# A change to a kernel

A Trainium2 kernel in raw Bass. Each change is traced through the code before it is run; then its result is given, and at the end why.

## The inputs

From the reference program:

~~~python
D_MODEL = 2048
BATCH = 1
SEQ = 256
DEPTH = 2
CHUNK = 64
N_EVEN = (DEPTH + 1) // 2
N_ODD = DEPTH // 2
POOL_WIDTH = D_MODEL // 2
POOL_WINDOWS = (2, 4, 8, 16)
POOL_GROUP = POOL_WIDTH // len(POOL_WINDOWS)
GLA_HEADS = 4
GLA_DV = (D_MODEL // 2) // GLA_HEADS
GLA_DK = GLA_DV // 2
GLA_GATE_RANK = 16
GLA_TAU = 16.0
OFF_Q = POOL_WIDTH
OFF_K = OFF_Q + GLA_HEADS * GLA_DK
OFF_V = OFF_K + GLA_HEADS * GLA_DK
OFF_R = OFF_V + GLA_HEADS * GLA_DV
OFF_LR = OFF_R + GLA_HEADS * GLA_DV
P_AB = OFF_LR + GLA_GATE_RANK
MIX_AB = POOL_WIDTH + GLA_HEADS * GLA_DV
ATT_HEADS = 16
ATT_HEAD_DIM = D_MODEL // ATT_HEADS
ATT_PAST_CHUNKS = 8
REL_CLIP = 256
FFN_DIM = 5504
CONV_WIDTH = 3
ALPHA = (2.0 * DEPTH) ** 0.25
BETA = (8.0 * DEPTH) ** -0.25
LN_EPS = 1e-5
kernel_name = "hybrid_pool_gla_chunkattn_deepnorm_adaln"
_drawn_inputs = setup_inputs
def setup_inputs(seed: int = 0) -> dict:
    key = jax.random.key(seed)
    ks = jax.random.split(key, 20)
    D = D_MODEL
    def nrm(k, shape, scale):
        return jax.random.normal(k, shape, jnp.float32) * scale
    return {
        "x": nrm(ks[0], (BATCH, SEQ, D), 1.0),
        "c": nrm(ks[1], (BATCH, D), 1.0),
        "w_ada": nrm(ks[2], (DEPTH, D, 6 * D), 0.2 * D ** -0.5),
        "b_ada": nrm(ks[3], (DEPTH, 6 * D), 0.01),
        "ln_g": 1.0 + nrm(ks[4], (DEPTH, 2, D), 0.02),
        "ln_b": nrm(ks[5], (DEPTH, 2, D), 0.02),
        "w_in_ab": nrm(ks[6], (N_EVEN, D, P_AB), D ** -0.5),
        "w_gate_lr": nrm(ks[7], (N_EVEN, GLA_GATE_RANK, GLA_HEADS * GLA_DK), GLA_GATE_RANK ** -0.5),
        "b_gate": nrm(ks[8], (N_EVEN, GLA_HEADS * GLA_DK), 0.1),
        "gla_norm_g": 1.0 + nrm(ks[9], (N_EVEN, GLA_HEADS * GLA_DV), 0.02),
        "w_pool": nrm(ks[10], (N_EVEN, len(POOL_WINDOWS), POOL_GROUP, POOL_GROUP), POOL_GROUP ** -0.5),
        "pool_scale": 1.0 + nrm(ks[11], (N_EVEN, POOL_WIDTH), 0.02),
        "w_out_ab": nrm(ks[12], (N_EVEN, MIX_AB, D), BETA * MIX_AB ** -0.5),
        "w_qkv": nrm(ks[13], (N_ODD, D, 3 * D), D ** -0.5),
        "rel_bias": nrm(ks[14], (N_ODD, ATT_HEADS, 2 * REL_CLIP + 1), 0.5),
        "w_o": nrm(ks[15], (N_ODD, D, D), BETA * D ** -0.5),
        "w_up": nrm(ks[16], (DEPTH, D, 2 * FFN_DIM), D ** -0.5),
        "conv_w": nrm(ks[17], (DEPTH, CONV_WIDTH, FFN_DIM), CONV_WIDTH ** -0.5),
        "conv_b": nrm(ks[18], (DEPTH, FFN_DIM), 0.02),
        "w_down": nrm(ks[19], (DEPTH, FFN_DIM, D), BETA * FFN_DIM ** -0.5),
    }
def setup_inputs(seed=0):
    import zlib
    import numpy as np
    out = dict(_drawn_inputs(seed))
    spreads = {}
    factors = {'b_ada': 5.477,
     'w_gate_lr': 3.425,
     'b_gate': 8.0,
     'gla_norm_g': 8.0,
     'pool_scale': 8.0,
     'conv_b': 8.0}
    for name, (base, spread) in spreads.items():
        noise = np.random.default_rng([zlib.crc32(name.encode()), seed]).standard_normal(out[name].shape)
        drawn = base * np.exp(spread * noise) if base else spread * noise
        out[name] = __import__('jax').numpy.asarray(drawn.astype(out[name].dtype))
    for name, factor in factors.items():
        out[name] = (out[name] * factor).astype(out[name].dtype)
    return out
~~~

## The kernel

This version passes the check below. Parts that the changes do not touch are left out, as marked.

~~~python
import concourse.bass as bass
from concourse import mybir
from contextlib import ExitStack
D = 2048
S = 256
P = 128
F = 5504
KT = D // P
NT = S // P
NCOL = 512
UNIT = 2048
CH = 64
# ... lines 13 to 15 left out
GH, GDV, GDK, GRANK, GTAU = 4, 256, 128, 16, 16.0
# ... lines 17 to 23 left out
DEPTH = 2
ALPHA = (2.0 * DEPTH) ** 0.25
EPS = 1e-5
FT = F // P
FT_A = 20
FT_B = FT - FT_A
# ... lines 30 to 33 left out
def plan():
    four = (4, 4, 4, 4)
    phases = []
    for layer in range(DEPTH):
        if layer % 2 == 0:
            phases += [(layer, "in", 8, four), (layer, "out", 4, four)]
        else:
            phases += [(layer, "qkv", 12, four), (layer, "o", 4, four)]
        phases += [(layer, "up_a", FT_A // 2, four), (layer, "down_a", 4, (4, 4, 4, 4, 2, 2)),
                   (layer, "up_b", FT_B // 2 + 1, four), (layer, "down_b", 4, (4, 4, 4, 4, 4, 3))]
# ... lines 44 to 56 left out
PART_SLOT = {IN_ORDER.index((c, 1)): n for n, c in enumerate(PART_CHUNKS)}
FULL_CHUNKS = [Q, K, R0, R1, P0, P1, V0, V1]
FULL_BANKS = {c: 2 * (n % 2) for n, c in enumerate(FULL_CHUNKS)}
FULL_SLOT = {IN_ORDER.index((c, 3)): n for n, c in enumerate(FULL_CHUNKS)}
# ... lines 61 to 65 left out
OUT_LAST = {IN_UNITS + OUT_ORDER.index((c, 3)): c for c in range(4)}
# ... lines 67 to 75 left out
UP_END = {UP_ORDER.index((c, 3)): c for c in range(3)}
UP_TOKEN = 3
# ... lines 78 to 80 left out
def up_t(layer, name, c):
    n = c - UP_TOKEN if name == "up_a" else c
    at = (FT_A // 2 - UP_TOKEN + FT_B // 2 + 1) * layer + n + (FT_A // 2 - UP_TOKEN if name == "up_b" else 0)
    return n, at, UP_ROUND[2 * n % 3], UP_ROUND[(2 * n + 1) % 3]
QKV_FIRST = [(c, j) for j in range(4) for c in (0, 1)]
QKV_UNITS, ATT_UNITS = 48, 64
QKV_COLS = [4 * s + g for g in range(4) for s in range(3)]
O_ORDER = [(0, 0), (0, 1), (0, 2), (1, 0), (1, 1), (1, 2), (0, 3), (1, 3)] + [(c, j) for c in (2, 3) for j in range(4)]
O_LAST = {c: QKV_UNITS + O_ORDER.index((c, 3)) for c in range(4)}
HEAD_SLOT = [12 * (h // 4) + 8 + (h % 4) * (2 if h < 12 else 1) for h in range(AH)]
SLOT_T = {a: h for h, a in enumerate(HEAD_SLOT)}
SLOT_S = {a + 1: h for h, a in enumerate(HEAD_SLOT)}
SLOT_PT = {a + 3: h for h, a in enumerate(HEAD_SLOT)}
SLOT_PV = {a + 4: h for h, a in enumerate(HEAD_SLOT)}
ADA_PAIRS = [(0, 0, g) for g in range(4)] + [(0, 2, n) for n in range(2)] + [(0, 3, g) for g in range(4)]
# ... lines 96 to 101 stand in the diff
    PH = plan()
    at = {}
    def fill(m, first, counts):
        left = [(m + k, r) for k in range(sum(counts) // KT) for r in range(KT)]
        for s, n in enumerate(counts):
            at[first + s] = at.get(first + s, []) + left[:n]
            left = left[n:]
        assert not left
    fill(1, -1, [4] * 4)
    fill(2, 3, [3, 3, 3, 3, 2, 2])
    fill(3, 9, [3, 3, 3, 3, 2, 2])
    fill(4, 15, [2, 2, 3, 2, 2, 3, 2, 2, 3, 2, 2, 3, 2, 2, 2, 1, 1, 1, 1, 2, 4, 4, 3, 3, 1, 3, 1, 3, 1, 1])
    first = PH[0, "up_a"]["unit"]
    fill(8, first - 4, [2, 2, 0, 0, 3, 3, 3, 3])
    fill(9, first + 4, [5, 5, 6])
    for m, layer in ((10, 0), (22, 1)):
        first = PH[layer, "up_a"]["unit"]
        fill(m, first + 16, [1, 2, 1] * 4)
        fill(m + 1, first + 28, [1, 2, 1] * 4)
    first = PH[0, "down_a"]["unit"] + 3
# ... lines 122 to 141 stand in the diff
    ACT = mybir.ActivationFunctionType
    AX = mybir.AxisListType
    PH = plan()
    ctx = ExitStack()
    with ctx:
        used = [2048]
        def region(size):
            at = used[0]
            used[0] += (size + 31) // 32 * 32
            return at
        def place(name, shape, at, dt=f32):
            return nc.alloc_sbuf_tensor_at(name, shape, dt, offset=at)
# ... lines 154 to 160 left out
        r_u = region(2 * KT * S * 4)
        uhl = place("u_hl", [P, KT, 2, S], r_u, f32r)
# ... lines 163 to 169 left out
        cols = place("cols", [P, n_cols], region(n_cols * 4))
        mod = place("mod", [P, DEPTH * 96], region(DEPTH * 96 * 4))
        ln_cols = place("ln_cols", [P, 2, KT], region(2 * KT * 4))
        silu_c = place("silu_c", [P, KT], region(KT * 4))
        small = place("small", [P, 192], region(192 * 4))
        assert used[0] <= 229368, used[0]
        xT = place("x_T", [P, KT, S], r_w + 32 * 1024)
# ... lines 177 to 182 left out
        xn_T = place("x_norm_T", [P, KT // 2, S], r_w + 35 * 1024)
# ... lines 184 to 191 left out
        sums_in = place("sums", [P, 2 * P], r_aux + 14 * 1024)
        w_lr = place("w_lr", [P, KT, GRANK], r_w + 32 * 1024)
# ... lines 194 to 206 left out
        w_lrh = place("w_lr_hi", [P, KT, GRANK], r_s + 10240, f32r)
        w_lrl = place("w_lr_lo", [P, KT, GRANK], r_s + 10240 + 1024, f32r)
# ... lines 209 to 215 left out
        ident, ones = cst(0), cst(1)
# ... lines 217 to 234 left out
        bank += [ctx.enter_context(nc.psum_tensor(f"bank{i}", [P, NCOL], f32)) for i in (6, 7)]
        T = bank[4:6]
        ada_p = bank[6]
        def att_o(h):
            return bank[7] if h < 12 else T[0]
        sems = {}
        def sem(name):
            if name not in sems:
                sems[name] = ctx.enter_context(nc.semaphore(name))
            return sems[name]
        w_loaded = [sem(f"w_loaded{i}") for i in range(RAW_SLOTS)]
        w_hi = sem("w_hi_done")
        w_lo = sem("w_lo_done")
        wh_used = sem("w_hi_used")
        w_used = sem("w_used")
        acc_free = sem("acc_free")
# ... lines 251 to 256 stand in the diff
            if m < 4:
                return r % ADA_FIRST, 2 * m + r // ADA_FIRST + 1
            return r % ADA_SLOTS, 8 + (m - 4) * (KT // ADA_SLOTS) + r // ADA_SLOTS + 1
        def ada_row_at(slot):
            return ada_w[:, slot, :] if slot < ADA_SLOTS else ada_more[:, slot - ADA_SLOTS, :]
        t_full = sem("t_full")
        t_free = sem("t_free")
        u32_done = sem("u32_done")
        u_hi_done = sem("u_hi_done")
        u_ready = sem("u_ready")
        U_FIRST, U_MIX, U_LN, U_ATT = 0, 8, {0: 16, 1: 24, 2: 48}, 32
# ... lines 268 to 274 left out
        h_bias = sem("hid_bias")
        h_tap = sem("hid_tap")
        h_conv = sem("hid_conv")
        h_gelu = sem("hid_gelu")
        h_mul = sem("hid_mul")
        h_hi = sem("hid_hi_done")
        h_lo = sem("hid_lo_done")
        y_half = sem("y_half")
        y_sum = sem("y_sum")
        y_done = sem("y_done")
        H0 = {"up_a": 0, "up_b": FT_A // 2}
# ... lines 286 to 292 stand in the diff
        def sum_bank(m):
            return T[1] if m in LATE_PAIRS else ada_p
        GATE_NO = {(0, 2): 1, (0, 5): 2, (1, 2): 3, (1, 5): 4}
        ROW_SRC = 15
        def evacuated(key, c):
            layer, name = key
            t = FT_A // 2 - UP_TOKEN + FT_B // 2 + 1
            less = t * layer
            if name in ("down_a", "up_b"):
                less += FT_A // 2 - UP_TOKEN
            if name == "down_b":
# ... lines 304 to 306 left out
        def unit_no(key, c, j):
            return PH[key]["unit"] + c * PH[key]["n"] + j
        @block.sync
        def _(sp):
            def load_row(m, r):
                layer, part, n = ADA_PAIRS[m]
                slot, _ = ada_slot(m, r)
                sp.wait_ge(a_step, m * KT + r + 1 + (0 if m < 4 else ADA_FIRST - ADA_SLOTS))
# ... lines 315 to 317 left out
            def load_unit(u, halves):
# ... lines 319 to 321 left out
                for s in range(-1, 3) if u == 3 else (u - RAW_SLOTS,) if u >= 7 else ():
                    for m, r in ADA_ROWS.get(s, ()):
# ... lines 324 to 328 left out
            def phase(key, lo, hi):
                layer, name = key
                ph = PH[key]
                first = [sum(ph["kts"][:j]) for j in range(ph["n"])]
# ... lines 333 to 340 left out
                for c in range(lo, hi):
                    for j in range(ph["n"]):
                        k = ph["kts"][j]
                        if name in ("up_a", "up_b"):
                            u = unit_no(key, c, j)
# ... lines 346 to 349 left out
                        else:
                            k0, half = base + first[j], (k + 1) // 2
                            load_unit(unit_no(key, c, j), lambda r: [
# ... lines 353 to 366 left out
            def mlp(layer, uses):
# ... lines 368 to 373 left out
                for j in range(2):
                    load_unit(unit_no((layer, "up_b"), 11, j), lambda r: [
# ... lines 376 to 382 left out
            sp.dma_start(rows[0:KT, ROW_SRC - 1, :], A["c"][0].rearrange("(r c) -> r c", c=P)
                         ).then_inc(sem("c_in"), 16)
            sp.dma_start(consts[:, :], A["consts"]).then_inc(sem("const_in"), 16)
            for r in range(KT):
# ... lines 387 to 391 left out
            for v in range(FRONT_UNITS):
# ... lines 393 to 407 left out
                if v == 20:
                    sp.wait_ge(a_step, A0 + 4 * KT)
                    sp.dma_start(sums_in[:, :], A["sums"]).then_inc(sem("pool_in"), 16)
# ... lines 411 to 417 left out
            sp.wait_ge(a_sum, SUM_NO[16, 0] + 1)
# ... lines 419 to 421 left out
            for v in range(ATT_UNITS):
                if v < QKV_UNITS:
                    c, j = QKV_FIRST[v] if v < 8 else (v // 4, v % 4)
                    load_quarter(ATT_U + v, w_q, QKV_COLS[c], j)
                else:
                    load_quarter(ATT_U + v, w_o, *O_ORDER[v - QKV_UNITS])
# ... lines 428 to 432 left out
                    gate_load(1, 2, 12)
                if v == 56:
                    sp.wait_ge(sem("att_max"), AH)
                    ln_load(2)
            mlp(1, 16)
            ln_load(3)
            out_v = out[0].rearrange("(t p) n -> p t n", p=P)
            for n in range(4):
                sp.wait_ge(sem("ln_affine"), 13 + n)
                sp.dma_start(out_v[:, :, n * NCOL:(n + 1) * NCOL], x[:, :, n * NCOL:(n + 1) * NCOL]
                             ).then_inc(sem("out_done"), 16)
# ... lines 444 to 449 stand in the diff
                    act.wait_ge(wh_used, u - 1)
                    act.wait_ge(w_lo, u + (RAW_SLOTS - 1))
                nc.scalar.activation(whi[:, u % HL_SLOTS, 0:width], raw[:, u % RAW_SLOTS, 0:width], ACT.Copy
                                     ).then_inc(w_hi, 1)
            def steps(key, lo, hi, mid=None, more=True):
                ph = PH[key]
# ... lines 456 to 461 stand in the diff
                            g_lower(*key, c)
                        hi_unit(unit_no(key, c, j), ph["kts"][j] * NCOL if j < own else UNIT)
                        if j == 2 and mid:
                            mid(c)
                    if key[1] in ("up_a", "up_b"):
                        a_lower(*key, c)
            def g_lower(layer, name, c):
                n, at, b, _ = up_t(layer, name, c)
                nf = 1 if name == "up_b" and c == 11 else 2
                act.wait_ge(g_full, at + 1)
                nc.scalar.activation(g_sum[:, 0:nf, :], pair[b // 2][:, 0:nf, S:2 * S], ACT.Copy).then_inc(g_low, 1)
            def a_lower(layer, name, c):
                n, at, _, b = up_t(layer, name, c)
                nf = 1 if name == "up_b" and c == 11 else 2
                act.wait_ge(w_used, unit_no((layer, name), c, 2 if nf == 1 else 4))
                nc.scalar.activation(a_sum_t[:, 0:nf, :], pair[b // 2][:, 0:nf, S:2 * S], ACT.Copy).then_inc(a_low, 1)
            def hid_out(key):
                def tail(c):
                    b = UP_BANKS[c]
                    act.wait_ge(w_used, PH[key]["unit"] + UP_ORDER.index((c, 3)) + 1)
                    for t in range(NT):
                        ins = nc.scalar.activation(g_tok[:, t, :], bank[b + t][:, :], ACT.Copy)
# ... lines 484 to 488 left out
            nc.scalar.activation(silu_c[:, :], bank[2][:, 0:KT], ACT.Silu).then_inc(sem("silu_c"), 1)
            def x_piece(v):
                act.wait_ge(sem("xT_full"), v + 1)
                nc.scalar.activation(xT[:, 2 * v:2 * v + 2, :], bank[7].rearrange("p (k s) -> p k s", k=2), ACT.Copy
                                     ).then_inc(sem("xT_out"), 1)
            def u_piece(v):
                act.wait_ge(a_out, 2 + SUM_NO[v // 2, 0])
                act.wait_ge(sem("xT_out"), v + 1)
                for k in range(2):
                    kt = 2 * v + k
                    ins = nc.scalar.activation(uhi[:, kt, :], xT[:, kt, :], ACT.Identity,
                                               scale=mod[:, kt + KT:kt + KT + 1], bias=mod[:, kt:kt + 1])
                ins.then_inc(u_hi_done, 1)
            def mix_piece(v, src, col):
                act.wait_ge(t_full, T_MIX + v + 1)
                act.wait_ge(u_ready, U_MIX + v + 1)
                for k in range(2):
                    ins = nc.scalar.activation(u32[:, v % 2, k * S:(k + 1) * S], src[:, k * S:(k + 1) * S],
                                               ACT.Identity, scale=cols[:, col + k:col + k + 1])
                ins.then_inc(t_free, 1)
                act.wait_ge(t_free, 2 + T_MIX + v + 1)
                nc.scalar.activation(uhi[:, 2 * v:2 * v + 2, :], u32[:, v % 2, :].rearrange("p (k s) -> p k s", k=2),
                                     ACT.Copy).then_inc(u_hi_done, 1)
            for v in range(2):
                x_piece(v)
            hi_unit(0)
            hi_unit(1)
# ... lines 516 to 521 stand in the diff
                    for v in (2, 3):
                        u_piece(v)
                hi_unit(s + 2)
                if s in PART_SLOT:
                    n = PART_SLOT[s]
                    c = PART_CHUNKS[n]
                    act.wait_ge(w_used, s + 1)
                    for t in range(NT):
                        ins = nc.scalar.activation(z[:, t, c * NCOL:(c + 1) * NCOL], bank[PART_BANKS[c] + t][:, :],
                                                   ACT.Copy)
                    ins.then_inc(sem("z_part"), 1)
                if s in (7, 10):
# ... lines 534 to 538 left out
                if s == 11:
                    act.wait_ge(sem("lr_in"), 16)
                    nc.scalar.activation(w_lrh[:, :, :], w_lr[:, :, :], ACT.Copy).then_inc(sem("lr_hi"), 1)
                if s == LR_SLOT + 1:
                    act.wait_ge(sem("lr_one"), 1)
                    act.wait_ge(sem("lr"), 1)
                    nc.scalar.activation(lrT[0:GRANK, :], bank[7][0:GRANK, 0:S], ACT.Copy).then_inc(sem("lr_out"), 1)
                if s == GATE_SLOT:
# ... lines 547 to 551 left out
                    nc.scalar.activation(kdec[:, :, :], kdec[:, :, :], ACT.Exp, scale=-1.0).then_inc(sem("ls"), 1)
                    act.wait_ge(sem("ls"), 2)
                    nc.scalar.activation(kdec[:, :, :], kdec[:, :, :], ACT.Ln, bias=1.0).then_inc(sem("ls"), 1)
                if s in HEAD_S1:
# ... lines 556 to 558 left out
                    nc.scalar.activation(kiT[:, h, :], T[0][:, 0:S], ACT.Exp, scale=-1.0)
# ... lines 560 to 567 left out
                for g in POOL_MEAN.get(s, ()):
                    act.wait_ge(sem("pool_T"), g + 1)
                    nc.scalar.activation(dT[:, g % 2], T[g % 2].rearrange("p (k s) -> p k s", k=2), ACT.Copy
# ... lines 571 to 576 left out
                if s == 35:
                    act.wait_ge(sem("gla_rs"), 1)
                    for h in range(GH):
                        for t in range(NT):
                            o = z[:, t, OFF_Q + h * GDV:OFF_Q + (h + 1) * GDV]
                            ins = nc.scalar.activation(o, o, ACT.Copy, scale=grs[:, t * GH + h:t * GH + h + 1])
# ... lines 583 to 588 left out
            def ln_piece(s, v):
                act.wait_ge(t_full, T_LN[s] + v + 1)
                act.wait_ge(u_ready, U_LN[s] + v + 1)
                for k in range(2):
                    kt = 2 * v + k
                    ins = nc.scalar.activation(u32[:, v % 2, k * S:(k + 1) * S], T[v % 2][:, k * S:(k + 1) * S],
                                               ACT.Identity, scale=ln_cols[:, 0, kt:kt + 1],
# ... lines 596 to 598 left out
                nc.scalar.activation(uhi[:, 2 * v:2 * v + 2, :],
                                     u32[:, v % 2, :].rearrange("p (k s) -> p k s", k=2), ACT.Copy
                                     ).then_inc(u_hi_done, 1)
            def ln_park(s, v):
                act.wait_ge(t_full, T_LN[s] + v + 1)
                nc.scalar.activation(xn_T[:, 2 * v - 8:2 * v - 6, :], T[v % 2].rearrange("p (k s) -> p k s", k=2),
                                     ACT.Copy).then_inc(t_free, 1)
            def ln_late_piece(s, v):
# ... lines 607 to 609 left out
                for k in range(2):
                    kt = 2 * v + k
                    ins = nc.scalar.activation(u32[:, v % 2, k * S:(k + 1) * S], xn_T[:, kt - 8, :], ACT.Identity,
                                               scale=ln_cols[:, 0, kt:kt + 1], bias=ln_cols[:, 1, kt:kt + 1])
                ins.then_inc(u32_done, 1)
                act.wait_ge(u32_done, 2 * s + v - 3)
                nc.scalar.activation(uhi[:, 2 * v:2 * v + 2, :],
                                     u32[:, v % 2, :].rearrange("p (k s) -> p k s", k=2), ACT.Copy
# ... lines 618 to 640 left out
            def hidden(layer, name, c, nf=2):
# ... lines 642 to 649 left out
                for k in range(nf):
                    src = T[1][:, k * S:(k + 1) * S] if token else g_sum[:, k, :]
                    ins = nc.scalar.activation(gc[:, k, :], src, ACT.Identity,
                                               scale=cols[:, col + 2 * FT + k:col + 2 * FT + k + 1],
                                               bias=cols[:, col + 3 * FT + k:col + 3 * FT + k + 1])
# ... lines 655 to 658 left out
                nc.scalar.activation(hhi[:, 2 * c:2 * c + nf, :], h32[:, 0:nf, :], ACT.Copy).then_inc(h_hi, 1)
            def mlp(layer):
                for name in ("up_a", "up_b"):
# ... lines 662 to 664 left out
                    if name == "up_a":
                        up_first(layer)
                        for j in range(2, 6):
                            hi_unit(unit_no(key, 3, j))
# ... lines 669 to 676 left out
                    else:
                        steps(key, 0, 1)
                    steps(key, 1 if name == "up_b" else 4, 11 if name == "up_b" else last + 1, mid=prev)
                    if name == "up_b":
                        hidden(layer, name, last - 1)
                        steps(key, last, last + 1)
                    hidden(layer, name, last, 1 if name == "up_b" else 2)
                    steps((layer, "down" + name[2:]), 0, 4, more=not (layer == DEPTH - 1 and name == "up_b"))
            ln_sd(0)
            mlp(0)
            ln_sd(1)
# ... lines 688 to 693 stand in the diff
                    ln_piece(1, 2 * u + 3)
                if u in (6, 7) or 8 <= u < QKV_UNITS and u % 4 == 3:
                    c = u - 6 if u < 8 else u // 4
                    at = QKV_COLS[c] * NCOL
                    act.wait_ge(w_used, ATT_U + u + 1)
                    for t in range(NT):
                        ins = nc.scalar.activation(qkv[:, t, at:at + NCOL], bank[2 * (c % 2) + t][:, :], ACT.Copy)
                    ins.then_inc(acc_free, 1)
                if u in SLOT_T:
                    h = SLOT_T[u]
                    act.wait_ge(sem("att_T"), h + 1)
                    nc.scalar.activation(qkT[:, h % 2, 0:S], T[0][:, 0:S], ACT.Copy, scale=float(AD) ** -0.5)
                    nc.scalar.activation(qkT[:, h % 2, S:2 * S], T[0][:, S:2 * S], ACT.Copy
# ... lines 707 to 717 left out
                if u in SLOT_PV:
                    h = SLOT_PV[u]
                    act.wait_ge(sem("att_o"), h + 1)
                    nc.scalar.activation(att_hi[:, :, h * AD:(h + 1) * AD],
                                         att_o(h)[:, 0:S].rearrange("p (t s) -> p t s", t=NT), ACT.Copy
                                         ).then_inc(u_hi_done, 1)
                if u in SLOT_S:
                    h = SLOT_S[u]
                    act.wait_ge(sem("att_rinv"), h + 1)
                    for a, b, t in ((0, P, 0), (P, 3 * P, 1)):
                        ins = nc.scalar.activation(prob[:, h % 2, a:b], prob[:, h % 2, a:b], ACT.Copy,
                                                   scale=rinv[:, h % 2, t:t + 1])
# ... lines 730 to 734 left out
        def _(dve):
# ... lines 736 to 746 left out
            def ada_row(m, r):
                slot, loads = ada_slot(m, r)
                acc, w = acc_of(m), ada_row_at(slot)
                dve.wait_ge(a_loaded[slot], 16 * loads)
                if r == 0:
                    nc.vector.tensor_scalar(acc[:, :], w, silu_c[:, 0:1], None, ALU.mult).then_inc(a_step, 1)
                else:
                    dve.wait_ge(a_step, m * KT + A0 + r)
                    nc.vector.scalar_tensor_tensor(acc[:, :], w, silu_c[:, r:r + 1], acc[:, :],
                                                   ALU.mult, ALU.add).then_inc(a_step, 1)
            def ada_evac(m, k):
                layer, part, n = ADA_PAIRS[m]
                dve.wait_ge(a_sum, SUM_NO[m, k] + 1)
                if part in (2, 5):
                    dve.wait_ge(sem("gate_in"), 16 * GATE_NO[layer, part])
                    to = gate[:, (2 * n + k) * NCOL:(2 * n + k + 1) * NCOL]
                    nc.vector.scalar_tensor_tensor(to, ada_p[:, :], 1.0, to, ALU.add, ALU.add).then_inc(a_out, 1)
# ... lines 764 to 772 stand in the diff
                        ln_quarters(2 * layer, n, n + 1).then_inc(sem("ln_quarter"), 1)
            def ln_quarters(s, first, last):
                at, ks = (48, 96, 144)[s], slice(4 * first, 4 * last)
                shift, scale = (mod[:, at + KT * i + 4 * first:at + KT * i + 4 * last] for i in range(2))
                g, b = (cols[:, c + s * KT + 4 * first:c + s * KT + 4 * last] for c in (C_LNG, C_LNB))
                nc.vector.tensor_tensor(ln_cols[:, 0, ks], g, scale, ALU.mult)
                link(nc.vector.tensor_tensor(ln_cols[:, 1, ks], b, scale, ALU.mult))
                return nc.vector.tensor_tensor(ln_cols[:, 1, ks], ln_cols[:, 1, ks], shift, ALU.add)
            def u_first(m):
                dve.wait_ge(a_out, 2 + SUM_NO[m, 0])
                dve.wait_ge(sem("xT_out"), 2 * m + 2)
                for v in (2 * m, 2 * m + 1):
                    for k in range(2):
                        kt = 2 * v + k
                        ins = nc.vector.tensor_scalar(u32[:, v % 2, k * S:(k + 1) * S], xT[:, kt, :],
                                                      mod[:, kt + KT:kt + KT + 1], mod[:, kt:kt + 1], ALU.mult, ALU.add)
# ... lines 789 to 791 left out
            def beside(s):
                for m, k in ADA_SUMS.get(s, ()):
                    ada_evac(m, k)
                for m, r in ADA_ROWS.get(s, ()):
                    ada_row(m, r)
            def steps(key, lo, hi, mid=None, tail=None, more=True, hold=False):
                ph = PH[key]
                for c in range(lo, hi):
                    own = 2 if key[1] == "up_b" and c == 11 else ph["n"]
                    for j in range(2, own + 2):
                        if tail and j == own + 1:
                            tail(c)
                        if (j < own or more or c != hi - 1) and not (hold and c == hi - 1 and j == own + 1):
                            lo_unit(unit_no(key, c, j), ph["kts"][j] * NCOL if j < own else UNIT)
                        if j == 2 and mid:
                            mid(c)
                        if key[1] == "up_a" and (c, j) in AFFINE_AT:
                            ln_affine(2 * key[0], AFFINE_AT.index((c, j)))
                        beside(unit_no(key, c, j - 2))
# ... lines 811 to 816 left out
            def y_out(key, first, stats, banks=(0, 2, 0, 2), ends=None):
                ph = PH[key]
                def tail(c):
                    y = Y0[key] + c
                    cs = slice(c * NCOL, (c + 1) * NCOL)
                    if (key, c) in Y_LAST:
                        dve.wait_ge(y_half, Y_LAST[key, c])
                        link(nc.vector.tensor_tensor(y_tmp[:, 0, :], bank[banks[c]][:, :], gate[:, cs], ALU.mult))
                        link(nc.vector.scalar_tensor_tensor(x[:, 0, cs], x[:, 0, cs], ALPHA if first else 1.0,
                                                            y_tmp[:, 0, :], ALU.mult, ALU.add))
                        nc.vector.bn_stats(bn[:, 0, c, :], x[:, 0, cs])
                        dve.wait_ge(w_used, ends[c] + 1 if ends else unit_no(key, c, ph["n"]))
# ... lines 829 to 831 left out
                        nc.vector.scalar_tensor_tensor(x[:, 1, cs], x[:, 1, cs], ALPHA if first else 1.0,
                                                       y_tmp[:, 1, :], ALU.mult, ALU.add).then_inc(y_sum, 1)
# ... lines 834 to 836 left out
                    dve.wait_ge(w_used, ends[c] + 1 if ends else unit_no(key, c, ph["n"]))
# ... lines 838 to 841 left out
                    for t in range(NT):
                        ins = nc.vector.scalar_tensor_tensor(x[:, t, cs], x[:, t, cs], ALPHA if first else 1.0,
                                                             y_tmp[:, t, :], ALU.mult, ALU.add)
# ... lines 845 to 853 left out
            def rstd(v, sdv, r, t, var_sem, sd_sem, n):
# ... lines 855 to 858 left out
                link(nc.vector.tensor_scalar(t, t, -0.5, 1.5, ALU.mult, ALU.add))
                link(nc.vector.tensor_tensor(r, r, t, ALU.mult))
            def layer_norm(s, last, after=None):
# ... lines 862 to 865 left out
                nc.vector.tensor_scalar(var, mv[:, :, 1], EPS, None, ALU.add).then_inc(sem("ln_var"), 1)
# ... lines 867 to 870 left out
                if last:
                    dve.wait_ge(sem("ln_in"), 32 * (s + 1))
                    for n in range(4):
# ... lines 874 to 878 left out
                        for t in range(NT):
                            ins = nc.vector.scalar_tensor_tensor(x[:, t, cs], x[:, t, cs], rs[:, t:t + 1],
                                                                 lnp[:, 1, cs], ALU.mult, ALU.add)
# ... lines 882 to 895 left out
            def up_first(layer):
# ... lines 897 to 905 left out
                for j in range(2, 6):
                    lo_unit(unit_no(key, 3, j))
                    if j < 4:
                        hidden(layer, "up_a", j - 1)
                    beside(unit_no(key, 3, j - 2))
                    if j == 4:
                        g_add(layer, "up_a", 3)
            def ln_affine(s, n):
# ... lines 914 to 921 left out
                for t in range(NT):
                    ins = nc.vector.tensor_tensor(x[:, t, cs], x[:, t, cs], lnp[:, 1, cs], ALU.add)
                ins.then_inc(sem("ln_affine"), 1)
            def half_sum(to, b, nf):
                both = pair[b // 2]
                return nc.vector.tensor_tensor(to[:, 0:nf, :], both[:, 0:nf, 0:S], to[:, 0:nf, :], ALU.add)
            def g_add(layer, name, c):
                n, at, g_bank, _ = up_t(layer, name, c)
                dve.wait_ge(g_low, at + 1)
                half_sum(g_sum, g_bank, 1 if name == "up_b" and c == 11 else 2).then_inc(g_added, 1)
            def hidden(layer, name, c, nf=2):
# ... lines 933 to 937 left out
                for tap, lag, s in ((1, 1, h_tap), (0, 2, h_conv)):
                    for k in range(nf):
                        at = col + tap * FT + k
                        src = T[1][:, k * S:(k + 1) * S - lag] if token else g_sum[:, k, 0:S - lag]
                        ins = nc.vector.scalar_tensor_tensor(gc[:, k, lag:S], src, cols[:, at:at + 1],
                                                             gc[:, k, lag:S], ALU.mult, ALU.add)
# ... lines 944 to 947 left out
                if not token:
                    at = up_t(layer, name, c)[1]
                    dve.wait_ge(a_low, at + 1)
                    half_sum(a_sum_t, up_t(layer, name, c)[3], nf).then_inc(a_added, 1)
                    dve.wait_ge(a_added, at + 1)
# ... lines 953 to 956 left out
                at = slice(2 * c, 2 * c + nf)
                nc.vector.tensor_tensor(hlo[:, at, :], h32[:, 0:nf, :], hhi[:, at, :].bitcast(f32), ALU.subtract
# ... lines 959 to 978 left out
            nc.vector.memset(t1[:, 1:2], 0.0).then_inc(a_step, A0)
            nc.vector.memset(var[:, 0:1], 0.0).then_inc(a_out, 1)
# ... lines 981 to 985 left out
            for r in range(KT):
                ada_row(0, r)
            dve.wait_ge(sem("rows_T"), 1)
            nc.vector.tensor_copy(cols[:, 0:C_CONV], bank[0][:, 0:C_CONV]).then_inc(sem("cols_in"), 1)
# ... lines 990 to 995 left out
            def gla_scores(h):
# ... lines 997 to 1003 left out
                for c in (1, 2):
                    ins = nc.vector.scalar_tensor_tensor(st[:, c, :], st[:, c - 1, :], decay[:, h, c:c + 1],
                                                         T[c - 1][:, S:2 * S], ALU.mult, ALU.add)
# ... lines 1007 to 1027 left out
            for s in range(FRONT_UNITS):
                if s == 2:
                    for m, r in ADA_ROWS[s]:
# ... lines 1031 to 1037 left out
                if s == 5:
                    dve.wait_ge(sem("rows_T"), 2)
                    nc.vector.tensor_copy(cols[:, C_CONV:n_cols], bank[7][:, 0:n_cols - C_CONV]
# ... lines 1041 to 1047 left out
                if s in FULL_SLOT:
# ... lines 1049 to 1052 left out
                    dve.wait_ge(sem("z_part"), PART_CHUNKS.index(c) + 1)
                    for t in range(NT):
                        ins = nc.vector.tensor_tensor(z[:, t, cs], z[:, t, cs], bank[FULL_BANKS[c] + t][:, :], ALU.add)
# ... lines 1056 to 1091 left out
                if s == 34:
                    dve.wait_ge(sem("gla_n"), GH)
                    nc.vector.tensor_scalar(gvar, gmv[:, :, 1], EPS, None, ALU.add).then_inc(sem("gla_var"), 1)
# ... lines 1095 to 1099 left out
            layer_norm(0, False, unit_no((0, "up_a"), 0, 1))
            mlp(0)
            layer_norm(1, False, ATT_U + 1)
            o_tail = y_out((1, "o"), True, True, ends={c: ATT_U + s for c, s in O_LAST.items()})
            for u in range(ATT_UNITS):
                if u in SLOT_S:
# ... lines 1106 to 1109 left out
                    nc.vector.tensor_tensor(sb[:, 0:P], sb[:, 0:P], toep[:, h, P - 1::-1], ALU.add)
                    nc.vector.tensor_tensor(sb[:, P:3 * P], sb[:, P:3 * P], toep[:, h, ::-1], ALU.add
# ... lines 1112 to 1126 left out
                if u < ATT_UNITS - 1:
                    lo_unit(ATT_U + u + 2)
# ... lines 1129 to 1141 left out
                beside(ATT_U + u)
            layer_norm(2, False, unit_no((1, "up_a"), 0, 1))
# ... lines 1144 to 1159 left out
        def _(pe):
            def unit(u, parts, u_of, first, last, banks, after=None, late=None, piece=None, by_tile=None):
# ... lines 1162 to 1175 left out
                if by_tile is not None:
                    for t in range(NT):
                        for n in range(count):
                            if late is not None and t == 0 and parts[n][1] == late[0]:
                                pe.wait_ge(h_lo, late[1])
                            product(h_at, whi, n, t, start=first and n == 0)
# ... lines 1182 to 1190 left out
                if piece is not None:
                    for half in range(2):
                        ns = range(half * (count // 2), (half + 1) * (count // 2))
                        pe.wait_ge(u_hi_done, piece + half + 1)
                        for n in ns:
                            for t in range(NT):
                                product(h_at, whi, n, t, start=first and n == 0)
# ... lines 1198 to 1201 left out
                else:
                    for n in range(count):
                        if late is not None and parts[n][1] == late[0]:
                            pe.wait_ge(h_lo, late[1])
                        for t in range(NT):
                            product(h_at, whi, n, t, start=first and n == 0)
                            ins = product(l_at, whi, n, t)
                ins.then_inc(wh_used, 1)
                pe.wait_ge(w_lo, u + (RAW_SLOTS + 1))
                for n in range(count):
                    for t in range(NT):
                        ins = product(h_at, wlo, n, t, stop=last and n == count - 1)
                ins.then_inc(w_used, 1)
            def ada_sum(m, k):
                acc = acc_of(m)
# ... lines 1217 to 1230 stand in the diff
                ph = PH[key]
                start = [sum(ph["kts"][:j]) for j in range(ph["n"])]
                layer = key[0]
                up = "up" + key[1][4:]
                last = PH[layer, up]["chunks"] - 1
                for c in range(4):
                    b = DOWN_BANKS[key[1]][c]
                    if c == 0:
                        pe.wait_ge(a_added, up_t(layer, up, last - 1)[1] + 1)
                    if c == 1:
                        pe.wait_ge(g_added, up_t(layer, up, last)[1] + 1)
# ... lines 1242 to 1245 left out
                    for j in range(ph["n"]):
                        unit(unit_no(key, c, j), [(k, start[j] + k) for k in range(ph["kts"][j])], (hhi, hlo),
                             j == 0, j == ph["n"] - 1, bank[b:b + 2], None, late,
                             by_tile=Y_LAST.get((key, c)) if j == ph["n"] - 1 else None)
                        beside(unit_no(key, c, j))
            def unit_T(u, kts, nf, banks, first, last, second):
# ... lines 1252 to 1254 left out
                def hi_part(s):
                    for i in range(nf):
                        for k, kt in enumerate(kts):
                            ins = nc.tensor.matmul(bank[banks[s] + i][:, :], tile(whi, k, s, i),
                                                   uhl[:, kt].rearrange("p a s -> p (a s)"),
                                                   start=first and k == 0, stop=False)
# ... lines 1261 to 1277 left out
            def up_chunks(key, lo):
                layer, name = key
                for c in range(lo, PH[key]["chunks"]):
                    nf = 1 if name == "up_b" and c == 11 else 2
                    n, at, g_bank, a_bank = up_t(layer, name, c)
                    if n == 0:
                        pe.wait_ge(acc_free, evacuated(key, 1) if name == "up_a" else evacuated(key, -2) + 1)
                    elif n == 1:
                        pe.wait_ge(*((h_mul, H_LAYER * layer + H0[name] + 4) if name == "up_a" else
                                     (acc_free, evacuated(key, -1) + 1)))
                    else:
                        pe.wait_ge(a_added, at - 1)
                    def second():
                        if n:
                            pe.wait_ge(g_added, at)
                        elif name == "up_a":
                            pe.wait_ge(acc_free, evacuated(key, 1) + 1)
                    for j in range(2 if nf == 1 else 4):
                        kts = range(8 * j, 8 * j + 8) if nf == 1 else range(4 * j, 4 * j + 4)
                        unit_T(unit_no(key, c, j), kts, nf, (g_bank, a_bank), j == 0, j == (1 if nf == 1 else 3),
# ... lines 1298 to 1300 left out
                        beside(unit_no(key, c, j))
            def hidden_T(layer, name, c, nf=2):
# ... lines 1303 to 1305 left out
                for s in range(2):
                    for k in range(nf):
                        for t in range(NT):
                            ins = nc.tensor.transpose(T[s][:, k * S + t * P:k * S + (t + 1) * P],
                                                      g_tok[:, t, (s * nf + k) * P:(s * nf + k + 1) * P], ident)
                ins.then_inc(h_T, 1)
            def up_first(layer):
# ... lines 1313 to 1315 left out
                for e, (c, j) in enumerate(UP_ORDER):
# ... lines 1317 to 1319 left out
                    if c == 2 and j == 0:
                        pe.wait_ge(a_out, SUM_NO[AFTER_UP[layer], 0] + 1)
# ... lines 1322 to 1327 left out
                    if e == 10:
                        if not layer:
                            pe.wait_ge(a_out, SUM_NO[LATE_PAIRS[1], 0] + 2)
# ... lines 1331 to 1343 left out
            def channels_T(src, to, base, v):
                pe.wait_ge(t_free, base + v + 1)
                for k in range(2):
                    for t in range(NT):
                        ins = nc.tensor.transpose(to[:, k * S + t * P:k * S + (t + 1) * P], src(t, 2 * v + k), ident)
                ins.then_inc(t_full, 1)
            def rows_T(first, last, to):
                sizes = [96] * 2 + [FT] * 8 + [8, 8, 64, 64]
                at = 0
                for i in range(first, last):
                    ins = nc.tensor.transpose(to[:, at:at + sizes[i]], rows[0:sizes[i], i, :],
                                              ident[0:sizes[i], 0:sizes[i]])
                    at += sizes[i]
                ins.then_inc(sem("rows_T"), 1)
            def x_T(v):
# ... lines 1359 to 1361 left out
                for k in range(2):
                    for t in range(NT):
                        ins = nc.tensor.transpose(bank[7][:, k * S + t * P:k * S + (t + 1) * P],
                                                  x[:, t, (2 * v + k) * P:(2 * v + k + 1) * P], ident)
# ... lines 1366 to 1368 left out
            nc.tensor.transpose(bank[2][:, 0:KT], rows[0:KT, ROW_SRC - 1, :], ident[0:KT, 0:KT]
# ... lines 1370 to 1375 left out
            def low_rank(first, last):
                to = bank[7][0:GRANK, 0:S]
                for kt in range(first, last):
                    nc.tensor.matmul(to, w_lrh[:, kt, :], uhi[:, kt, :], start=kt == 0, stop=False)
                    nc.tensor.matmul(to, w_lrh[:, kt, :], ulo[:, kt, :], start=False, stop=False)
                    ins = nc.tensor.matmul(to, w_lrl[:, kt, :], uhi[:, kt, :], start=False, stop=kt == KT - 1)
                return ins
            def gla_T(h):
                if h:
                    pe.wait_ge(sem("qk_dec"), h)
                for t in range(NT):
                    ts = slice(t * P, (t + 1) * P)
                    at = slice(h * GDK, (h + 1) * GDK)
                    nc.tensor.matmul(T[0][:, ts], loga[:, t, at], sum_inc, start=True, stop=True)
                    nc.tensor.matmul(T[1][:, S + t * P:S + (t + 1) * P], sum_suf, loga[:, t, at], start=True, stop=True)
                    nc.tensor.transpose(T[0][:, S + t * P:S + (t + 1) * P],
                                        z[:, t, OFF_Q + h * GDK:OFF_Q + (h + 1) * GDK], ident)
                    ins = nc.tensor.transpose(T[1][:, ts], z[:, t, OFF_K + h * GDK:OFF_K + (h + 1) * GDK], ident)
# ... lines 1394 to 1445 left out
            for u in range(FRONT_UNITS):
                if u < IN_UNITS:
                    c, j = IN_ORDER[u]
                    b = PART_BANKS[c] if j < 2 else FULL_BANKS[c]
                    first, last, piece = j % 2 == 0, j % 2 == 1, U_FIRST + 2 * j
                    if j == 0 and PART_CHUNKS.index(c) >= 3:
                        pe.wait_ge(sem("z_part"), PART_CHUNKS.index(c) - 2)
                    if j == 2:
                        n = FULL_CHUNKS.index(c)
# ... lines 1455 to 1458 left out
                else:
                    c, j = OUT_ORDER[u - IN_UNITS]
                    b = OUT_BANKS[c]
                    first, last, piece = j == 0, j == 3, U_MIX + 2 * j
# ... lines 1463 to 1465 left out
                unit(u, [(k, 4 * j + k) for k in range(4)], (uhi, ulo), first, last, bank[b:b + 2], piece=piece,
# ... lines 1467 to 1480 left out
                if u == LR_SLOT + 1:
                    low_rank(12, KT).then_inc(sem("lr"), 1)
# ... lines 1483 to 1504 left out
                for v in Y_B_T.get(u, ()):
                    pe.wait_ge(sem("y_b"), v - 3)
                    if v == 5:
                        pe.wait_ge(a_out, 1 + SUM_NO[5, 1] + 1)
# ... lines 1509 to 1525 left out
            def att_prob_T(h):
# ... lines 1527 to 1531 left out
                for j in range(3):
                    ins = nc.tensor.transpose(bank[7][:, j * P:(j + 1) * P], prob[:, h % 2, j * P:(j + 1) * P], ident)
# ... lines 1534 to 1545 left out
            def att_heads_T(h):
# ... lines 1547 to 1551 left out
                for j in range(2):
                    for t in range(NT):
                        ins = nc.tensor.transpose(T[0][:, j * S + t * P:j * S + (t + 1) * P],
                                                  qkv[:, t, j * D + h * AD:j * D + (h + 1) * AD], ident)
                ins.then_inc(sem("att_T"), 1)
            for u in range(ATT_UNITS):
# ... lines 1558 to 1565 left out
                unit(ATT_U + u, [(k, 4 * j + k) for k in range(4)], u_of, j == 0, j == 3,
# ... lines 1567 to 1578 left out
                beside(ATT_U + u)
# ... lines 1580 to 1582 left out
def constant_tables():
# ... lines 1584 to 1589 left out
    sums = np.zeros((P, 2 * P), np.float32)
    sums[:, 0:P] = (same & (j <= i)) / GTAU
    sums[:, P:2 * P] = (same & (j > i)) / GTAU
# ... lines 1593 to 1598 left out
    return {"consts": consts, "sums": sums, "band": band}
# ... lines 1600 to 1613 left out
~~~

## The check

Each version is built for the chip and then run in the instruction-level simulator with its race detector on. The run must end, and the outputs must be finite and agree with the reference within bounds. A version can fail by a data race, a semaphore race, a deadlock, NaN or inf, wrong values, a read of memory that it has not written, or a refusal by the build. The simulator fills memory that was never written with NaN and refuses most reads of bytes that still belong to an earlier tile.

## Change 1, to the kernel above

~~~diff
--- before.py
+++ after.py
@@ -96,6 +96,7 @@
 ADA_PAIRS += [(0, 5, n) for n in range(2)] + [(1, 0, g) for g in range(4)] + [(1, 3, g) for g in range(2)]
 ADA_PAIRS += [(1, 2, n) for n in range(2)] + [(1, 3, g) for g in (2, 3)] + [(1, 5, n) for n in range(2)]
 LATE_PAIRS = (8, 9)
+FOLDED = (2, 12, 13, 14, 15, 16, 17, 20, 21)
 UP_PIECES = {0: {1: (2, 3), 5: (4, 5), 8: (6, 7)}, 1: {1: (2, 3), 2: (4, 5), 3: (6, 7)}}
 AFTER_UP = {0: 8, 1: 22}
 def ada_plan():
@@ -122,20 +123,22 @@
     for m in range(12, 16):
         fill(m, first + KT * (m - 12), [1] * KT)
     fill(16, first + 64, [1, 1, 1, 2, 1, 1, 1, 1, 1, 2, 1, 1, 1, 1])
-    fill(17, first + 78, [2, 2, 2, 2, 2, 2, 1, 1, 1, 1])
+    fill(17, first + 78, [2] * 8)
     first = PH[1, "qkv"]["unit"]
     for n, m in enumerate((18, 19, 20, 21)):
         fill(m, first + (4, 18, 32, 45)[n], [1, 2, 1] * 4)
     ends = {m: max(s for s in at if (m, KT - 1) in at[s]) for m in range(1, len(ADA_PAIRS))}
     sum_at = {m: s + 2 for m, s in ends.items()}
     sum_at |= {m: ends[m] + 1 for m in LATE_PAIRS} | {1: 2, 2: 12, 3: 16, 6: 39}
+    sum_at |= {m: sum_at[m] + 1 for m in FOLDED if m > 6}
+    folds = {sum_at[m] - 1: m for m in FOLDED}
     sums, number = {}, {(0, 0): 0}
     for m in range(1, len(ADA_PAIRS)):
         for k in range(2 if ADA_PAIRS[m][1] in (2, 5) else 1):
             sums.setdefault(sum_at[m] + k, []).append((m, k))
             number[m, k] = len(number)
     assert [r for s in sorted(at) for r in at[s]] == [(m, r) for m in range(1, len(ADA_PAIRS)) for r in range(KT)]
-    return at, sums, number
+    return at, sums, number, folds
 def build(nc, A, out):
     f32, f32r, i32 = mybir.dt.float32, mybir.dt.float32r, mybir.dt.int32
     ALU = mybir.AluOpType
@@ -251,6 +254,8 @@
         a_loaded = [sem(f"ada_loaded{i}") for i in range(ADA_FIRST)]
         a_step = sem("ada_step")
         a_sum = sem("ada_summed")
+        a_fold = sem("ada_folded")
+        a_fold_out = sem("ada_fold_out")
         a_out = sem("ada_out")
         A0 = ADA_FIRST
         def ada_slot(m, r):
@@ -286,7 +291,7 @@
         H_LAYER = FT_A // 2 + FT_B // 2 + 1
         Y0 = {(0, "out"): 0, (0, "down_a"): 4, (0, "down_b"): 8, (1, "o"): 12, (1, "down_a"): 16,
               (1, "down_b"): 20}
-        ADA_ROWS, ADA_SUMS, SUM_NO = ada_plan()
+        ADA_ROWS, ADA_SUMS, SUM_NO, ADA_FOLDS = ada_plan()
         ATT_U = PH[1, "qkv"]["unit"]
         def acc_of(m):
             return acc_alt if m in (1, 3, 5, 7, 9) else acc_aux if m in (11, 12, 14, 16, 23) else ada_acc
@@ -444,6 +449,11 @@
             sp.wait_ge(sem("out_done"), 4 * 16)
         @block.scalar
         def _(act):
+            def fold_out(s):
+                if s in ADA_FOLDS:
+                    m = ADA_FOLDS[s]
+                    act.wait_ge(a_fold, FOLDED.index(m) + 1)
+                    nc.scalar.activation(acc_of(m)[:, 0:2 * P], ada_p[:, 0:2 * P], ACT.Copy).then_inc(a_fold_out, 1)
             def hi_unit(u, width=UNIT):
                 act.wait_ge(w_loaded[u % RAW_SLOTS], 32 * (u // RAW_SLOTS + 1))
                 if u >= HL_SLOTS:
@@ -456,6 +466,7 @@
                 for c in range(lo, hi):
                     own = 2 if key[1] == "up_b" and c == 11 else ph["n"]
                     for j in range(2, own + 2):
+                        fold_out(unit_no(key, c, j - 2) - 1)
                         if j >= own and not more and c == hi - 1:
                             continue
                         if key[1] in ("up_a", "up_b") and j == own + 1:
@@ -516,6 +527,7 @@
             for v in range(2):
                 u_piece(v)
             for s in range(FRONT_UNITS):
+                fold_out(s - 1)
                 if s == 2:
                     for v in (2, 3):
                         x_piece(v)
@@ -688,6 +700,7 @@
             ln_piece(1, 0)
             ln_piece(1, 1)
             for u in range(ATT_UNITS):
+                fold_out(ATT_U + u - 1)
                 hi_unit(ATT_U + u + 2)
                 if u < 3:
                     ln_piece(1, 2 * u + 2)
@@ -764,9 +777,15 @@
                 else:
                     at = 96 * layer + KT * part + 4 * n
                     p = sum_bank(m)
-                    nc.vector.tensor_tensor(mod[:, at:at + 4], p[:, 0:4], cols[:, at:at + 4], ALU.add)
+                    shift, scale = p[:, 0:4], p[:, 4:8]
+                    four = lambda tile, a: tile[:, a:a + 4]
+                    if m in FOLDED:
+                        p = p[:, 0:2 * P].rearrange("p (k q r) -> p q k r", k=2, q=4)[:, :, :, 0]
+                        shift, scale = p[:, 0:2, :], p[:, 2:4, :]
+                        four = lambda tile, a: tile[:, a:a + 4].rearrange("p (q k) -> p q k", q=2)
+                    nc.vector.tensor_tensor(four(mod, at), shift, four(cols, at), ALU.add)
                     at += KT
-                    nc.vector.scalar_tensor_tensor(mod[:, at:at + 4], p[:, 4:8], 1.0, cols[:, at:at + 4],
+                    nc.vector.scalar_tensor_tensor(four(mod, at), scale, 1.0, four(cols, at),
                                                    ALU.add, ALU.add).then_inc(a_out, 1)
                     if part == 3 and n >= 2:
                         dve.wait_ge(a_out, SUM_NO[m, k] + 2)
@@ -1217,14 +1236,28 @@
                 pe.wait_ge(a_step, m * KT + (A0 + KT))
                 pe.wait_ge(a_out, SUM_NO[m, k] + 1)
                 p = sum_bank(m)
-                if ADA_PAIRS[m][1] in (2, 5):
+                if m in FOLDED:
+                    pe.wait_ge(a_fold_out, FOLDED.index(m) + 1)
+                    for n in range(2):
+                        ins = nc.tensor.transpose(p[:, n * P:(n + 1) * P], acc[:, n * P:(n + 1) * P], ident)
+                elif ADA_PAIRS[m][1] in (2, 5):
                     ins = nc.tensor.matmul(ada_p[:, :], ones, acc[:, k * NCOL:(k + 1) * NCOL], start=True, stop=True)
                 else:
                     for q in range(8):
                         ins = nc.tensor.matmul(p[:, q:q + 1], acc[:, q * P:(q + 1) * P], ones[:, 0:1],
                                                start=True, stop=True)
                 ins.then_inc(a_sum, 1)
+            def ada_fold(m):
+                acc = acc_of(m)
+                pe.wait_ge(a_step, m * KT + (A0 + KT))
+                pe.wait_ge(a_out, SUM_NO[m, 0] + 1)
+                for q in range(4):
+                    ins = nc.tensor.matmul(ada_p[32 * q:32 * q + 32, 0:2 * P], ones[:, 0:32],
+                                           acc[:, 2 * P * q:2 * P * (q + 1)], start=True, stop=True)
+                ins.then_inc(a_fold, 1)
             def beside(s):
+                if s in ADA_FOLDS:
+                    ada_fold(ADA_FOLDS[s])
                 for m, k in ADA_SUMS.get(s, ()):
                     ada_sum(m, k)
             def down(key, late):
~~~

### Trace

1. The diff, hunk by hunk.
- `FOLDED = (2, 12, 13, 14, 15, 16, 17, 20, 21)` names pairs.
- `ada_plan`: pair 17's fill becomes `[2] * 8`. The new `sum_at` line adds one unit for every folded pair above 6. `folds` maps unit `sum_at[m] - 1` to m and is returned.
- New semaphores `a_fold` and `a_fold_out`. The tuple unpack gains `ADA_FOLDS`.
- ACT gets `fold_out`: it copies `ada_p[:, 0:256]` into `acc_of(m)[:, 0:256]`. It is called in `steps`, in the front loop and in the attention loop.
- DVE `ada_evac` reads a strided view of `ada_p` for folded pairs.
- PE `ada_sum` does two transposes for folded pairs. New `ada_fold` does four matmuls into partition quadrants of `ada_p`. `beside` calls it before the sums.

2. Does the folded arithmetic give the same numbers? Matmul q has stationary `ones[:, 0:32]` and moving `acc[:, 256q:256q+256]`, and its output is `ada_p[32q:32q+32, 0:256]`. Each output row holds the column sums of acc columns 256q+j. The ACT copy puts that in `acc[:, 0:256]`. Transpose n gives p[r, 128n+32q+i] = colsum(256q+128n+r). The view `(k q r) -> p q k r` with r = 32, taking element 0, gives colsum of block 2q+k. Shift takes q = 0, 1 (blocks 0 to 3) and scale takes q = 2, 3 (blocks 4 to 7). `four` indexes `mod` at 2q+k. For q=1, k=0 that is block 2 going to at+2, which is right.

3. Are the operands legal? The outputs start at partitions 0, 32, 64 and 96 and span 32 partitions, the column tiles that the Trainium skill's TensorE page describes. Each group uses `start=True` in its own quadrant and is complete in one matmul, so no partial sum is lost. The output is 1 KiB wide, within one bank. ACT reads PSUM and writes SBUF. DVE has one PSUM input, `ada_p`, beside an SBUF `cols`. All are allowed.

4. Are the folded pairs all of the shift/scale kind? `ADA_PAIRS` numbers: 0–3 (0,0,·), 4–5 (0,2,·), 6–9 (0,3,·), 10–11 (0,5,·), 12–15 (1,0,·), 16–17 (1,3,0/1), 18–19 (1,2,·), 20–21 (1,3,2/3), 22–23 (1,5,·). None of the nine has part 2 or 5, and none is in `LATE_PAIRS`, so `sum_bank` gives `ada_p` for both fold and transposes.

5. Do the row counts and the numbering hold? `[2] * 8` sums to 16, so the fill has its 16 rows. The folds come in the order of `FOLDED`, because their units rise with m. The waits `FOLDED.index(m) + 1` run 1 to 9, with one increment each from PE on `a_fold` and from ACT on `a_fold_out`. No count is shared.

6. Does ACT reach each fold? Pair 2 folds at unit 11, and the front loop calls `fold_out(11)` at s = 12. Let the layer-0 down_a start at D. Then `first` is D+3. Pair 12 ends at D+18, folds at D+20 and sums at D+21. Pair 16 ends at D+80, folds at D+82 and sums at D+83. Pair 17 ends at D+88, folds at D+90 and sums at D+91. `steps` calls `fold_out(unit - 1)` for each unit, including units skipped by `continue`, because the call stands above it. Pairs 20 and 21 use the attention loop. No missing call is visible.

7. Is the accumulator still held when the next pair starts? `ada_row` with r == 0 overwrites `acc` by `tensor_scalar(acc[:, :], w, silu_c...)` and waits only for `a_loaded[slot]`. Reuse is therefore protected where, in DVE program order, the evacuation of the earlier pair, which waits on `a_sum`, comes before that row. In `beside(s)` evacuations precede rows of the same s. Each tight reuse has to be checked.
- Pairs 12, 14, 16 are in `acc_aux`: 12 sums at D+21, 14 starts at D+35; 14 ends at D+50 and sums at D+53, 16 starts at D+67. Fine.
- Pairs 13, 15, 17 are in `ada_acc`: 13 ends at D+34 and sums at D+37, 15 starts at D+51; 15 sums at D+69, 17 starts at D+81. Fine.
- Pair 2 sums at 12 and pair 4 starts at 15. Fine.
- 17 sums at D+91 and 18 starts at qkv+4. Fine.

8. Pairs 20 and 21. `acc_of` lists neither in `acc_alt` (1,3,5,7,9) nor in `acc_aux` (11,12,14,16,23), so both use `ada_acc`. With Q = `PH[1, "qkv"]["unit"]`, pair 20 fills Q+32 over 12 slots and ends at Q+43. Pair 21 fills from Q+45 with `[1, 2, 1] * 4`, so row (21, 0) stands at Q+45. Before the change `sum_at[20]` was Q+45: `ada_evac(20, 0)` came first in the same `beside`, then row (21, 0). After the change `sum_at[20]` is Q+46 and the fold is at Q+45.

9. Does another wait order it? DVE at u = 45 runs `beside(Q+45)`: no evacuation stands there, and `ada_row(21, 0)` writes all of `ada_acc` once its row is loaded. `load_row` waits on `a_step`, which DVE itself raises, not on `a_fold` or `a_sum`. PE at u = 45 finishes the unit, raises `w_used`, and only then issues `ada_fold(20)`, reading `ada_acc` after waits on `a_step` (pair 20 complete) and an earlier `a_out`. Even a DVE wait for unit 45's `w_used` would fall before the fold. ACT's copy into `ada_acc[:, 0:256]` at u = 46 and PE's transposes at Q+46 come later still, and DVE's first waits that cover them come at u = 46, after row (21, 0). Part of the body of the DVE attention loop is left out, but no wait there before `beside(ATT_U + 45)` can be on this fold unless it names the new semaphores, which the diff adds in no DVE line.

10. Consequence: DVE's write of `ada_acc` is unordered with PE's fold reads and with ACT's copy. The values would also be damaged: pair 20 may fold pair 21's first row, and ACT overwrites 256 columns of that row. No wait cycle arises: PE waits for ACT's `a_fold_out`, ACT waits for PE's `a_fold`, raised one unit earlier, and DVE waits for `a_sum`.

11. Pair 21 into 22: 21 ends at Q+56 and sums at Q+59, while 22 starts in the layer-1 up phase after 64 attention units. That closes.

12. Weighing: algebra, legality and counts close. The reuse of `ada_acc` from pair 20 to 21 is open on every schedule, since the protecting evacuation now stands one unit after the overwriting row. The race detector should meet it before any output comparison; wrong values rank second. The forecast is a data race.

Verdict before the run: it fails with a data race (chance of passing: 4 in 100).

### Result

The version failed with a data race.

~~~text
RaceCondition: Single-core race (core 0)
WRITE(ada_acc_53) without proper synchronization with prior op READ(ada_acc_53) which is PE instruction #6502, but this WRITE is only synchronized with PE instructions through #6501.
Prior Instruction I-16195 :  PE Matmult wait:S[ada_out]>=27 out=[dt.float32@bank6_set:[[512, 32], [1, 256]]] in=[dt.float32@ada_acc_53_set:[[1024, 128], [1, 256]], dt.float32@consts_57_set+128:[[256, 128], [1, 32]]] start_tensor_calc=True stop_tensor_calc=True tile_size=(128, 32) tile_position=(0, 0) 
Current Instruction I-7374 : DVE TensorScalarPtr wait:S[ada_loaded0]>=1232 out=[dt.float32@ada_acc_53_set:[[1024, 128], [1, 1024]]] in=[dt.float32@ada_w_52_set:[[4096, 128], [1, 1024]], dt.float32@silu_c_61_set:[[16, 128], [1, 1]]] op0=AluOpType.mult reverse0=False op1=AluOpType.bypass reverse1=False apply_transpose=False is_tensor_scalar_addr=False is_scalar_tensor_tensor=False is_tensor_tensor_scan=False negate_second_output=False  update:S[ada_step]++1
~~~

## Trying a fix

Step 8 found it. The DVE write is row `(21, 0)`; the PE read is quadrant 0 of `ada_fold(20)`, since `ada_out` 27 is `SUM_NO[20, 0] + 1`. The repair tried puts pair 20's evacuation before that row: pair 21 starts at Q+46.

~~~diff
--- before.py
+++ after.py
@@ -127,5 +127,5 @@
     first = PH[1, "qkv"]["unit"]
     for n, m in enumerate((18, 19, 20, 21)):
-        fill(m, first + (4, 18, 32, 45)[n], [1, 2, 1] * 4)
+        fill(m, first + (4, 18, 32, 46)[n], [1, 2, 1] * 4)
     ends = {m: max(s for s in at if (m, KT - 1) in at[s]) for m in range(1, len(ADA_PAIRS))}
     sum_at = {m: s + 2 for m, s in ends.items()}
~~~

At Q+46 `beside` evacuates pair 20 before row (21, 0), and its `a_sum` wait covers the fold, the copy and the transposes. Pair 21 now ends at Q+57, folds at Q+59 and sums at Q+60, inside the 64 attention units and before pair 22. Row order and counts stay. The risk is a hidden second fault or a wait in left-out attention lines, which seems small. Chance of passing: 87 in 100.

The patched version passed the check.

The passing run shows that the moved start closes the race and that no second fault lay behind it in the simulator; the patched version was not run on a chip. The patch cures the fault and keeps all nine folds. It gives up one unit of lead: pair 21's rows, fold and sum come a unit later. Exempting pair 20 from the new `sum_at` line is another place, untested.

## Why change 1 failed

The rule comes from the code: the `a_sum` wait in `ada_evac`, taken earlier in DVE's program order, keeps a later pair's first write behind the other engines' reads of the same accumulator. In the passing kernel pair 20's sum stood at Q+45, and `beside` ran it ahead of that unit's rows.

A chip would be exposed too: the Trainium skill's architecture page says engines synchronise only through semaphores.

The trace in hindsight. The forecast was right. Steps 8 and 9 decided it, and step 8 holds. Step 9's finding holds too, but its last sentence is too narrow: a DVE wait for a PE increment raised by an instruction after the fold would also order the write behind the fold's reads, without naming a new semaphore. Recounted and holding: pair 12's fold at D+20, pair 17's sum at D+91, pair 21's sum at Q+59 and the nine folds. Step 9 leaned in part on left-out DVE lines of the attention loop; the message settles that no wait there covers the fold. Step 10's ACT overwrite and wrong sums were not shown, because the run stopped at a race. The patched version passes with the same fold algebra, operands and new semaphores, which bears out steps 2 to 5 in the simulator, and with them the calls that step 6 looked for.

To carry over. When a change moves a consumer of a shared accumulator one slot later, recount for each pair of users of that buffer whether the next user's first write still comes after the wait that frees it, above all where both stood in the same slot before.
